# A change to a kernel

A Trainium2 kernel in Tile. Each change is traced through the code before it is run; then its result is given, and at the end why.

## The inputs

From the reference program:

~~~python
D_MODEL = 1024
BATCH = 1
SEQ = 128
DEPTH = 1
DEC_BATCH = 1
DEC_SEQ = 512
PAST_LEN = 256
GRID_W = 64
CHUNK = 128
N_RET_HEADS = 4
RET_DK = D_MODEL // 8
RET_DV = D_MODEL // 4
RET_QK = N_RET_HEADS * RET_DK
RET_V = N_RET_HEADS * RET_DV
N_SG_GROUPS = 4
SG_WIDTH = D_MODEL
SG_GROUP = SG_WIDTH // N_SG_GROUPS
D_FF = ((8 * D_MODEL // 3 + 127) // 128) * 128
N_MOD = 9
ROPE_THETA = 10000.0
EPS = 1e-6
IN_SIZES = (RET_QK, RET_QK, RET_V, RET_V, SG_WIDTH, SG_WIDTH, 2 * D_MODEL)
IN_WIDTH = sum(IN_SIZES)
IN_SPLITS = tuple(int(s) for s in np.cumsum(IN_SIZES)[:-1])
kernel_name = "hybrid_retention_gmlp_diffusion_step"
_first_inputs = setup_inputs
_narrow_inputs = setup_inputs
~~~

The reference program's inputs, by name, type and shape:

~~~text
x_prompt: float32 [1, 128, 1024]
x_sample: float32 [1, 512, 1024]
state_ret_fwd: float32 [1, 1, 4, 128, 256]
state_ret_bwd: float32 [1, 1, 4, 128, 256]
c: float32 [1, 1024]
c_ctx: float32 [1024]
w_ada: float32 [1, 1024, 9216]
b_ada: float32 [1, 9216]
g_norm: float32 [1, 6, 1024]
w_ffn1_in: float32 [1, 1024, 5632]
w_ffn1_out: float32 [1, 2816, 1024]
w_in: float32 [1, 1024, 7168]
ret_decay_logit: float32 [1, 2, 4]
g_ret: float32 [1, 1024]
w_ret_br: float32 [1, 1024, 1024]
g_sg: float32 [1, 1024]
b_sg: float32 [1, 1024]
w_sp: float32 [1, 4, 128, 128]
b_sp: float32 [1, 4, 128]
w_sg_br: float32 [1, 1024, 1024]
w_out: float32 [1, 1024, 1024]
w_ffn2_in: float32 [1, 1024, 5632]
w_ffn2_out: float32 [1, 2816, 1024]
~~~

## The kernel

This version passes the check below. Parts that the changes do not touch are left out, as marked.

~~~python
from collections import deque
from contextlib import ExitStack
import numpy as np
import concourse.bass as bass
import concourse.tile as tile
from concourse import mybir
from concourse._compat import with_exitstack
F32 = mybir.dt.float32
F32R = mybir.dt.float32r
I32 = mybir.dt.int32
BF16 = mybir.dt.bfloat16
AF = mybir.ActivationFunctionType
ALU = mybir.AluOpType
PSUM = bass.MemoryType.PSUM
# ... lines 15 to 25 stand in the diff
NAHEAD = 5
RING = 5
RAW = 3
PEP = (0, 1, 2, 4, 7)
COLS = {"A": (0, NA), "B": (NA, T)}
GROUPS = {"A": ((0, NA, 0),), "B": ((NA, LAT, 0), (LAT, T, 1))}
@with_exitstack
def hybrid_kernel(ctx, tc, xT, wada, smalls, win1, wout1, wgrp, wmix, win2, wout2,
                  s0f, s0b, gsg, bsg, wsp, bsp, rope, consts,
                  yT, nsf, nsb):
    nc = tc.nc
    ctx.enter_context(tc.manual_schedule())
    const = ctx.enter_context(tc.tile_pool(name="const", bufs=1))
    ring = ctx.enter_context(tc.tile_pool(name="ring", bufs=1))
    stat = ctx.enter_context(tc.tile_pool(name="stat", bufs=1))
    nrm = ctx.enter_context(tc.tile_pool(name="nrm", bufs=1))
    pm = ctx.enter_context(tc.tile_pool(name="pm", bufs=5, space=PSUM))
    px = ctx.enter_context(tc.tile_pool(name="px", bufs=3, space=PSUM))
    dram = ctx.enter_context(tc.tile_pool(name="dram", bufs=1, space=bass.MemoryType.DRAM))
# ... lines 45 to 98 stand in the diff
            else:
                hi, lo = (t[:, :w // P, where * P:(where + 1) * P] for t in (HH, HL))
            A.copy(hi, raw)
            (eng or (V if i % 2 else G)).tensor_tensor(lo, raw, r32(hi), op=ALU.subtract)
            wts[i] = (hi, lo)
            state["prep"] += 1
    def take(ahead=2, eng=None):
# ... lines 106 to 111 stand in the diff
    ones = const.tile([P, P], F32, name="ones")
    V.memset(ones, 1.0)
    mods = const.tile([P, 2, 72], F32, name="mods")
    small = const.tile([P, 152], F32, name="small")
    gn = small[:, 0:48].rearrange("p (i k) -> p i k", i=6)
    bada_s, gret_s, lgm = small[:, 48:120], small[:, 120:128], small[:, 128:136]
    cT = small[:, 136:152].rearrange("p (g k) -> p g k", g=2)
    sv = const.tile([P, 2, 6, KT], F32, name="sv")
    Dm = const.tile([P, NH, P], F32, name="Dm")
    Gfb = const.tile([P, NH, 2, P], F32, name="Gfb")
# ... lines 122 to 128 stand in the diff
    xscr = dram.tile([P, KT, T], F32, name="xscr")
    def newton_rsqrt(pool, dst, src, scale, tag):
        n = dst.shape[-1]
        v = pool.tile([P, 8], F32, tag="nv", name=f"nv{tag}", bufs=2)[:, :n]
        y = pool.tile([P, 8], F32, tag="ny", name=f"ny{tag}", bufs=2)[:, :n]
        t = pool.tile([P, 8], F32, tag="nt", name=f"nt{tag}", bufs=2)[:, :n]
        V.tensor_scalar(v, src, scale, EPS, op0=ALU.mult, op1=ALU.add)
        V.tensor_scalar(y.bitcast(I32), v.bitcast(I32), -0.5, float(0x5F3759DF), op0=ALU.mult, op1=ALU.add)
        V.tensor_scalar(v, v, -0.5, None, op0=ALU.mult)
        for it in range(3):
# ... lines 139 to 141 left out
            for b in range(n):
                c = slice(b, b + 1)
                V.scalar_tensor_tensor((dst if it == 2 else y)[:, c], t[:, c], 1.5, y[:, c], op0=ALU.add, op1=ALU.mult)
    def mm3(ps, w, h, ks, c0, c1, kk0=0, start=None, stop=None):
        whi, wlo = w
        hh, hl = h
        for n, k in enumerate(ks):
            wc = kk0 + n
            first = (n == 0) if start is None else (start and n == 0)
            last = (n == len(ks) - 1) if stop is None else (stop and n == len(ks) - 1)
            PE.matmul(ps, lhsT=whi[:, wc, :], rhs=hh[:, k, c0:c1], start=first, stop=False)
            PE.matmul(ps, lhsT=whi[:, wc, :], rhs=hl[:, k, c0:c1], start=False, stop=False)
            PE.matmul(ps, lhsT=wlo[:, wc, :], rhs=hh[:, k, c0:c1], start=False, stop=last)
    def tok_mm(ps, w, k, c):
        whi, wlo = w
        tk = slice(c * P, (c + 1) * P)
        PE.matmul(ps, lhsT=HH[:, k, tk], rhs=whi[:, k % 2, :], start=k == 0, stop=False)
        PE.matmul(ps, lhsT=HL[:, k, tk], rhs=whi[:, k % 2, :], start=False, stop=False)
        PE.matmul(ps, lhsT=HH[:, k, tk], rhs=wlo[:, k % 2, :], start=False, stop=k == KT - 1)
    class Norm:
# ... lines 162 to 168 left out
        def square(self, src, sq=None):
# ... lines 170 to 176 left out
        def add(self, sq, eng):
            if eng is PE:
                self.terms.append(sq)
            else:
                eng.tensor_tensor(self.acc, self.acc, sq, op=ALU.add)
        def colsum(self, cs=None):
            nb = self.n // P
            if cs is None:
                cs = px.tile([P, 512], F32, tag="px", name=f"cs{self.tag}")
# ... lines 186 to 190 left out
        def rsqrt(self):
            nb = self.n // P
# ... lines 193 to 197 left out
    def ntmp(pool, n, name):
        return pool.tile([P, NA], F32, tag="ntmp", name=name, bufs=5)[:, :n]
    def h_pre(pool, part, R, X, k, si, mi, tag, act=False):
        c0, c1 = COLS[part]
# ... lines 202 to 213 left out
        c0, c1 = COLS[part]
        eng.tensor_tensor(HL[:, k, c0:c1], hf, r32(HH[:, k, c0:c1]), op=ALU.subtract)
    def x_tile(pool, part, R, X, Y, k, si, tag):
        c0, c1 = COLS[part]
# ... lines 218 to 224 left out
    def ada_load(upto):
        while adas["dma"] < min(upto, 72):
            d = adas["dma"]
            if d < 16 and d % NWA >= WA:
                wa = (st_tiles + F1_tiles)[d % NWA - WA]
            else:
                wa = pa.tile([P, 1024], F32, tag="wa", name=f"wa{d}", bufs=WA)
# ... lines 232 to 236 left out
        V.tensor_tensor_reduce(out=jk, in0=adas[t], in1=cb[:, 0, :], scale=1.0, scalar=0.0,
                               op0=ALU.mult, op1=ALU.add, accum_out=mods[:, 0, ADA[t]:ADA[t] + 1])
    def ada_ctx(t):
        jk = pa.tile([P, 1024], BF16, tag="junk", name=f"junkc{t}", bufs=1)
        V.tensor_tensor_reduce(out=jk, in0=adas[t], in1=cb[:, 1, :], scale=1.0, scalar=0.0,
                               op0=ALU.mult, op1=ALU.add, accum_out=mods[:, 1, ADA[t]:ADA[t] + 1])
    def ada_step(n):
        for _ in range(n):
# ... lines 245 to 259 left out
    def mod_done(c):
        V.tensor_tensor(mods[:, :, c * 8:c * 8 + 8], mods[:, :, c * 8:c * 8 + 8],
                        bada_s[:, c * 8:c * 8 + 8].unsqueeze(1).to_broadcast([P, 2, 8]), op=ALU.add)
        if c in NORM_OF:
            i = NORM_OF[c]
            gb = gn[:, i, :].unsqueeze(1).to_broadcast([P, 2, KT])
            src = mods[:, :, c * 8:c * 8 + 8]
# ... lines 267 to 270 left out
    class Boundary:
        def __init__(self, X, Y, SRC, kt, accumulate, si, sn, mn, tag, spill=None, out=None, pre=()):
# ... lines 273 to 280 left out
        def run(self, script):
            for op in script.split():
                c, _, arg = op.partition(":")
                if c in "VG":
                    stream(state["prep"] + 1, ENG[c])
                elif c[0] in self.lead:
                    self.lead[c[0]](*([int(c[1:])] if c[1:] else []), *([int(x) for x in arg]))
                elif c[0] == "d":
                    self.pre[int(c[1])]()
                else:
                    p, k, e = c[1], c[2:3], c[3:]
                    getattr(self, "op_" + c[0])(p, *([int(k)] if k else []), *([ENG[e]] if e else []))
        def op_w(self, p, m, last=False):
# ... lines 294 to 302 left out
        def op_e(self, p, m):
            c0, c1 = COLS[p]
            y, ps = self.Y[:, m, c0:c1], self.t.pop(("m" + p, m))
            if self.accumulate:
                V.tensor_tensor(y, y, ps, op=ALU.add)
            else:
                A.copy(y, ps)
        def op_q(self, p, m):
            c0, c1 = COLS[p]
            self.t["q" + p, m] = self.n1[p].square(self.Y[:, m, c0:c1])
        def op_u(self, p, m, eng):
            self.n1[p].add(self.t.pop(("q" + p, m)), eng)
# ... lines 315 to 318 left out
        def op_s(self, p):
            self.n1[p].spread()
            if self.sn is not None:
                self.n2[p] = Norm(nrm, p, f"{self.tag}x{p}")
        def op_x(self, p, k):
            self.t["x" + p, k] = x_tile(nrm, p, self.n1[p].R, self.X, self.Y, k, self.si, self.tag)
        def op_p(self, p, k):
            c0, c1 = COLS[p]
            self.n2[p].square(self.X[:, k, c0:c1], self.t["x" + p, k])
        def op_y(self, p, k, eng):
            self.n2[p].add(self.t.pop(("x" + p, k)), eng)
        def op_o(self, p, k=None, single=False):
            c0, c1 = COLS[p]
            if k is None:
                SP.dma_start(self.spill[:, :, c0:c1], self.X[:, :, c0:c1])
# ... lines 334 to 339 stand in the diff
            self.n2[p].rsqrt()
        def op_S(self, p):
            self.n2[p].spread()
        def op_h(self, p, k, eng):
            self.t["h" + p, k] = h_pre(nrm, p, self.n2[p].R, self.X, k, self.sn, self.mn, self.tag, eng is A)
        def op_l(self, p, k, eng):
            h_post(p, self.t.pop(("h" + p, k)), k, eng)
        def op_z(self, p, k):
            for g0, g1, g in GROUPS[p]:
                y = self.Y[:, k, g0:g1]
                A.activation(y, y, AF.Copy, scale=sv[:, g, self.si, k:k + 1])
        def op_r(self, p):
            c0, c1 = COLS[p]
            r = self.t["r" + p] = self.n1[p].acc
            A.copy(r, self.n1[p].R[:, :c1 - c0])
        def op_g(self, p, k, eng):
            c0, c1 = COLS[p]
            y = self.Y[:, k, c0:c1]
            eng.tensor_tensor(y, y, self.n1[p].R[:, :c1 - c0] if eng is V else self.t["r" + p], op=ALU.mult)
        def op_f(self, p, k, eng):
            x = self.X[:, k, slice(*COLS[p])]
            eng.tensor_tensor(x, x, self.Y[:, k, slice(*COLS[p])], op=ALU.add)
    ENG = {"V": V, "G": G, "A": A, "P": PE, "s": True}
    H = (HH, HL)
# ... lines 364 to 370 stand in the diff
            A.activation(s, pa_, AF.Silu)
            V.tensor_tensor(s, s, pb_, op=ALU.mult)
            A.copy(hh[:, j, c0:c1], s)
            V.tensor_tensor(hl[:, j, c0:c1], s, r32(hh[:, j, c0:c1]), op=ALU.subtract)
        def blockB(f, j, w, later=False, free=False):
            psB = (px if free else pm).tile([P, 512], F32, tag="px" if free else "pm", name=f"pB{tag}{f}")
            def one():
                mm3(psB[:, 0:nb], w[0], H, range(KT), NA, T)
            def two():
                mm3(psB[:, nb:2 * nb], w[1], H, range(KT), NA, T)
                evac(f, j, "B", psB[:, :nb], psB[:, nb:2 * nb])
            if later:
                return [one, two]
# ... lines 384 to 390 stand in the diff
                pool, HID = opener()
                hh, hl = HID
                finish(lambda i: evac(i, i, "A", pss[2 * i][:, :NA], pss[2 * i + 1][:, :NA]))
                for i in range(2):
                    blockB(f + i, i, ws[2 * i:2 * i + 2], free=i == 0)
                    stream(state["use"] + 2 * i + 1)
                lead = list(zip(ws[4:], pss[4:]))
                f += 2
            while f < f1:
                pair = []
                for ab in "ab":
                    if lead:
                        pair.append(lead.pop(0))
                    else:
                        w, ps = take(), psum(f"p{ab}{tag}{f}")
                        mm3(ps[:, :NA], w, H, range(KT), 0, NA)
                        pair.append((w, ps))
                (wa, psa), (wb, psb) = pair
                evac(f, f - f0, "A", psa[:, :NA], psb[:, :NA])
                if defer and f == NF - 1:
                    state["hfree"] = True
                    deferred = blockB(f, f - f0, (wa, wb), True)
                else:
# ... lines 414 to 420 stand in the diff
                        c0, c1 = COLS[part]
                        ps = psum(f"po{tag}{p}{m}{part}")
                        mm3(ps[:, :c1 - c0], w, HID, range(f1 - f0), c0, c1)
                        if p == 0:
                            A.copy(Y[:, m, c0:c1], ps[:, :c1 - c0])
                        else:
# ... lines 427 to 432 stand in the diff
        d2 i dw2 d4 c0 c1 c2 q0 dw5 q1 q2 q3 c3 q4 q5 q6 d12 s1 T0:4 T1:48 d10 q7 A dx s0 T2 R G V T3:32 m0 h0
        m1 d3 s3 g0 H1 k0:0 V k0:1 dw1 g1 G k1:0 s2 T4:48 k0:2 V L6 L7 k1:1 m3 k1:2 h3 T5:8 k0:3 m2 k0:4 M7
        T8:48 H2 T9:24 l2 M6 k1:3 m4 h4 N1 g3 d16 L10 L11 N0 l4 m5 H5 k1:4 L12 M10 k2 N2 S6 L13 k3 k4 m6 M11
        T14:16 M12 S10 S7 S11 h6 M13 Y S13 T15:48 m7 Z h7 g5 b0 n5 b1 b2 S12 g6 n3 B0 b3 B1 g7 b4 B4 a5 B2 n6 C3
        k5 b6 k6 b7 C6 k7 C7 B5"""
    START2 = ""
    B1A = """
        V wA0 G mA0 G V eA0 wA2 qA0 V mA3 mA5 wA6 mA6 wA1 mA1 mA2 mA4 eA3 eA5 G eA6 qA5 uA5V eA2 eA1 qA3 qA2 qA1
        qA6 uA2V eA4 uA6G mA7 eA7 qA4 uA4G uA3G uA1G qA7 d0 uA7V cA nA G d1 sA xA2 xA3 xA0 xA5 G wB1 pA0 pA3 mB0
        yA3G mB1 mB4 eB1 xA1 pA5 pA1 pA2 xA4 eB0 xA6 xA7 pA6 qB0 pA4 yA5G yA2G yA1G eB4 yA6G pA7 yA7P wB3 wB5
        yA4P mB3 mB5 mB2 eB3 eB5 eB2 G qB4 qB3 qB2 qB1 qB5 uB3V uB5G uB2G uB4G CA NA mB6 eB6 V G qB6 uB6V SA
        hA0A mB7 uB1V eB7 lA0G qB7 uB7P hA1V lA1G hA2A lA2G cB nB k0:1 k0:2 k1:1 k1:2 sB k0:0 k2:2 k2:1 k1:0
        hA4A hA3A xB0"""
    B1B = """
# ... lines 447 to 450 left out
        k6:4 k7:4 oA oB V V E3 E4"""
    B2A = """
        V G V wA0 mA0 mA1 mA2 wA3 G eA1 mA3 wA4 eA0 G eA3 qA0 qA3 qA1 mA5 mA6 mA4 eA2 G eA6 eA5 eA4 qA4 qA2 mA7
        qA6 qA5 eA7 uA1V uA2V uA5V wB0 qA7 uA6V uA4V uA3V uA7V cA mB0 nA wB1 sA mB1 eB0 G xA0 xA2 G xA1 xA7 xA4
        xA3 wB5 pA0 eB1 pA2 pA1 yA1G yA2G mB5 mB3 xA6 xA5 pA4 qB0 eB5 mB2 pA7 eB3 pA3 qB1 eB2 pA6 qB2 pA5 yA4G
        uB1G mB4 yA6P yA3V yA7V yA5V V G G qB3 CA uB2V NA uB3V mB6 SA eB6 eB4 qB4 hA0V qB5 hA1V lA0V uB4G mB7
        uB5G lA1G qB6 G eB7 hA2V qB7 hA4A k0:0 uB6V lA2V uB7V k0:1 k0:2 k0:3 k1:3 k0:4 cB hA3A k1:2 k1:0 k1:4
        hA5A nB sB k2:2 lA5V xB2 xB0 xB4 lA3G lA4G xB3 pB0 k3:2 k2:3 k2:0 pB4 pB2 hA6A xB1 pB3 pB1 yB4G k3:3
        k1:1 k2:4 k4:2 k0:5 k2:1 yB1P k3:1 k3:4 yB2G yB3G lA6G xB6 xB7 xB5 k5:2 k3:0 k4:0 k4:4 k4:3 k1:5 k5:3
        pB7 pB6 pB5 yB6V yB5V hA7V yB7G lA7G k6:2 k2:5 CB k6:3 k5:4 k4:1 NB k7:2 SB k5:0 k7:3 k6:4 k5:1 k3:5
        k4:5 k6:1 k6:0 k7:1 k7:0 k5:5 k6:5 k7:5 k7:4"""
# ... lines 462 to 468 stand in the diff
        eB7 uB6V qB7 uB7P cB zB7 zB6 zB2 nB sB rB gB4G gB0V gB1V fB0V oB0s fB4G oB4s gB3V gB2V fB1G oB1s fB2V
        oB2s gB7V fB3G oB3s gB5V fB7G gB6V fB5V oB5s oB7s fB6V oB6s"""
    def decays(pool, dst):
        e = pool.tile([P, 8], F32, name="lg_e")
# ... lines 473 to 477 left out
        V.tensor_tensor(e, e, lgm, op=ALU.min)
        A.activation(e, e, AF.Exp)
        yield
        V.tensor_scalar(z, e, 2.0, None, op0=ALU.add)
        V.reciprocal(z, z)
        V.tensor_tensor(z, z, e, op=ALU.mult)
        V.tensor_tensor(z2, z, z, op=ALU.mult)
        V.memset(acc, 1.0 / 19)
        for n in (17, 15, 13, 11, 9, 7, 5, 3, 1):
            V.tensor_tensor(acc, acc, z2, op=ALU.mult)
            V.tensor_scalar(acc, acc, 1.0 / n, None, op0=ALU.add)
            if n in (15, 9):
                yield
        V.tensor_tensor(acc, acc, z, op=ALU.mult)
        V.tensor_scalar(lg, lgm, 0.0, None, op0=ALU.min)
        V.scalar_tensor_tensor(lg, acc, -2.0, lg, op0=ALU.mult, op1=ALU.add)
# ... lines 494 to 498 left out
        A.activation(gC, lg, AF.Exp, scale=float(P))
# ... lines 500 to 511 left out
        V.tensor_scalar(Gfb, Gfb, QS, None, op0=ALU.mult)
    with ExitStack() as es:
# ... lines 514 to 518 left out
        dst = pa.tile([P, 4, P], F32, name="dst")
# ... lines 520 to 527 left out
        pes = [px.tile([P, 512], F32, tag="px", name=f"adaps{i}") for i in range(2)]
        hfs, ws1, ps1, cps = {}, [], [], []
# ... lines 530 to 584 left out
        def o_k(k, us="01234"):
            for i in map(int, us):
                if len(ps1) == i:
                    ps1.append(psum(f"pAf1_{i}"))
                mm3(ps1[i][:, :NA], ws1[i], H, [k], 0, NA, kk0=k, start=k == 0, stop=k == KT - 1)
        OPS = {
            "c": o_c, "s": o_s, "q": o_q, "d": lambda *xs: [o_d(x) for x in xs], "T": o_T, "m": o_m, "S": o_S, "h": o_h, "H": lambda k: o_h(k, False), "b": o_b, "a": lambda k: o_b(k, True), "N": o_N, "k": o_k,
            "i": lambda: A.activation(cT, cT, AF.Silu),
            "V": lambda: ws1.append(take(0, V)),
            "G": lambda: ws1.append(take(0, G)),
            "L": ada_lat,
            "M": lambda t: G.tensor_tensor(adas[t], adas[t], cb[:, 1, :], op=ALU.mult),
            "X": ada_ctx,
            "l": lambda k: h_post("A", hfs[k], k, V),
            "g": lambda k: h_post("A", hfs[k], k, G),
            "B": lambda k: h_post("B", hfs[KT + k], k, G),
            "C": lambda k: h_post("B", hfs[KT + k], k, V),
            "n": lambda k: mod_first(k, 1),
            "A": lambda: (nxA.colsum(), nxA.rsqrt()), "R": nxA.spread,
            "Y": lambda: (nxB.colsum(pes[1][:, 256:512]), nxB.rsqrt()), "Z": nxB.spread,
        }
        def run(script):
            for op in script.split():
                arg = op[1:].split(":")
                OPS[op[0]](*([] if not arg[0] else [arg[0] if op[0] == "d" else int(arg[0])]), *arg[1:])
        def finish(evac):
            evac(0)
            evac(1)
# ... lines 613 to 619 stand in the diff
            cnt["n"] += 1
            if cnt["n"] == 1:
                cnt["dec"] = decays(pa, dst)
            next(cnt["dec"], None)
            if kind == 0:
                ada_step(2)
            elif cnt["n"] % 4:
                ada_step(1)
        def open_hidden():
# ... lines 629 to 635 stand in the diff
        state["nwx"] = 2
        b1 = Boundary(F0, F1, HID, kt, True, 1, 2, 3, "n1", spill=xscr, pre=deferred)
        g0 = range(state["use"], state["use"] + 5)
        state["use"] += 5
        pg0, pg1 = {}, {}
        def o_k0(k, *cs):
            for c in cs:
                if c not in pg0:
                    pg0[c] = psum(f"pg0{c}")
                tok_mm(pg0[c], wts[g0[k // 2]], k, c)
        def o_k1(k, *cs):
            for c in cs:
                if c not in pg1:
                    pg1[c] = psum(f"pg1{c}")
                tok_mm(pg1[c], wts[g0[4]], k, c)
        b1.lead = {"k": o_k0, "K": o_k1}
        b1.run(B1A)
    bg = deque()
    def bgrun(n=1):
        for _ in range(n):
            if bg:
                bg.popleft()()
    with tc.tile_pool(name="mix1", bufs=1, reuse_waits="tile") as ph:
        rp = ph.tile([P, 2, 4, 64], F32, name="rp")
        SP.dma_start(rp, rope)
        def head_evac(h):
            vs = {}
            def go(c, ps):
                if not vs:
                    vs["qk"] = ph.tile([P, NCK, 256], F32, tag="qk", name=f"qk{h}", bufs=1)
                A.copy(vs["qk"][:, c, :], ps[:, :256])
                vh, vl = vs[c] = [ph.tile([P, 256], F32R, tag="v" + x, name=f"v{x}{h}{c}", bufs=8) for x in "hl"]
                A.copy(vh, ps[:, 256:])
                if h == 0:
                    t = ntmp(nrm, 256, f"v{c}")
                    A.copy(t, ps[:, 256:])
                    G.tensor_tensor(vl, t, r32(vh), op=ALU.subtract)
                else:
                    V.tensor_tensor(vl, ps[:, 256:], r32(vh), op=ALU.subtract)
# ... lines 675 to 678 left out
        def head_tasks(h, v):
# ... lines 680 to 696 left out
            def s_kd():
                hi, lo = t["kd"] = [ph.tile([P, NCK, 2, P], F32R, tag=f"kd{i}", name=f"kd{h}{i}", bufs=1) for i in range(2)]
# ... lines 699 to 702 left out
            def s_tr(cs):
                def go():
                    ps = px.tile([P, 512], F32, tag="px", name=f"tr{h}{cs[0]}")
                    for n, c in enumerate(cs):
                        for j in range(2):
                            PE.transpose(ps[:, (2 * n + j) * P:(2 * n + j + 1) * P], qkv[:, c, j * P:(j + 1) * P], ident)
                    A.copy(t["qkT"][:, cs[0]:cs[-1] + 1].rearrange("p c j d -> p (c j d)"), ps[:, :len(cs) * 256])
# ... lines 710 to 715 left out
            def s_sc(cs):
                def go():
                    if "sT" not in t:
                        t["sT"] = [ph.tile([P, NCK, P], F32R, tag=f"sT{i}", name=f"sT{h}{i}", bufs=1) for i in range(2)]
                    ps = px.tile([P, 512], F32, tag="px", name=f"sc{h}{cs[0]}")
                    for n, c in enumerate(cs):
                        PE.matmul(ps[:, n * P:(n + 1) * P], lhsT=t["qkT"][:, c, 1, :], rhs=t["qkT"][:, c, 0, :], start=True, stop=True)
                    n = len(cs)
                    s = ntmp(nrm, n * P, f"sT{h}{cs[0]}").rearrange("p (c d) -> p c d", c=n)
                    hi, lo = (x[:, cs[0]:cs[0] + n, :] for x in t["sT"])
                    V.tensor_tensor(s, ps[:, :n * P].rearrange("p (c d) -> p c d", c=n),
                                    Dm[:, h, :].unsqueeze(1).to_broadcast([P, n, P]), op=ALU.mult)
                    A.copy(hi, s)
                    G.tensor_tensor(lo, s, r32(hi), op=ALU.subtract)
                return go
            def s_st(pairs):
                def go():
                    if "S" not in t:
                        t["S"] = ph.tile([P, 2, 3, 256], F32, tag="S", name=f"S{h}", bufs=1)
                    S = t["S"]
                    ps = px.tile([P, 512], F32, tag="px", name=f"ds{h}{pairs[0]}")
                    for n, (d, c) in enumerate(pairs):
                        mm3v(ps[:, n * 256:(n + 1) * 256], [x[:, c, d, :] for x in t["kd"]], v[c], True)
                    for n, (d, c) in enumerate(pairs):
                        pn = ps[:, n * 256:(n + 1) * 256]
                        if c == 4:
                            ns = ntmp(nrm, 256, f"ns{h}{d}")
                            A.copy(ns, pn)
                            SP.dma_start((nsf, nsb)[d][h], ns)
                            continue
                        to = c + 1 if d == 0 else c - 1
                        edge = 0 if d == 0 else 3
                        prev = t["st"][:, d, :] if c == edge else S[:, d, c - 1 + d, :]
                        V.scalar_tensor_tensor(S[:, d, to - 1 + d, :], prev, gC[:, d * NH + h:d * NH + h + 1], pn, op0=ALU.mult, op1=ALU.add)
                return go
            def s_pv(cs):
                def go():
                    if "rn" not in t:
                        t["rn"] = r32(ph.tile([P, NCK, 256], F32R, tag="kd0", name=f"rn{h}", bufs=1))
                    ps = px.tile([P, 512], F32, tag="px", name=f"pv{h}{cs[0]}")
                    for n, c in enumerate(cs):
                        o = ps[:, n * 256:(n + 1) * 256]
                        mm3v(o, [x[:, c, :] for x in t["sT"]], v[c], c == 4)
                        if c < 4:
                            sf = t["st"][:, 0, :] if c == 0 else t["S"][:, 0, c - 1, :]
                            sb = t["st"][:, 1, :] if c == 3 else t["S"][:, 1, c, :]
                            PE.matmul(o, lhsT=t["qs"][:, 0, c, :], rhs=sf, start=False, stop=False)
                            PE.matmul(o, lhsT=t["qs"][:, 1, c, :], rhs=sb, start=False, stop=True)
                    n = len(cs)
                    st6 = ph.tile([P, 2, 6], F32, tag="st6", name=f"st6{h}{cs[0]}", bufs=2)
                    mv = ph.tile([P, 2, 2], F32, tag="mv", name=f"mv{h}{cs[0]}", bufs=2)
                    for i in range(n):
                        V.bn_stats(st6[:, i, :], ps[:, i * 256:(i + 1) * 256])
                        V.bn_aggr(mv[:, i, :], st6[:, i, :])
                    rs = ph.tile([P, 2], F32, tag="rs2", name=f"rs{h}{cs[0]}", bufs=2)
                    newton_rsqrt(ph, rs[:, :n], mv[:, :n, 1], 1.0, f"pv{h}{cs[0]}")
                    for i, c in enumerate(cs):
                        V.tensor_scalar(t["rn"][:, c, :], ps[:, i * 256:(i + 1) * 256], mv[:, i, 0:1], rs[:, i:i + 1],
                                        op0=ALU.subtract, op1=ALU.mult)
                return go
            def s_rt(cs):
                def go():
                    n = len(cs)
                    ps = px.tile([P, 512], F32, tag="px", name=f"rt{h}{cs[0]}")
                    for a in range(2):
                        for i, c in enumerate(cs):
                            o = (a * n + i) * P
                            PE.transpose(ps[:, o:o + P], t["rn"][:, c, a * P:(a + 1) * P], ident)
                    A.copy(F0[:, 2 * h:2 * h + 2, cs[0] * P:(cs[-1] + 1) * P], ps[:, :2 * n * P].rearrange("p (a t) -> p a t", a=2))
# ... lines 785 to 790 left out
        ahead = {1: (wts[g0[4]], pg1)}
# ... lines 792 to 816 left out
        def vs_evac(j):
            def go(c, ps):
                o = VS[:, c, j * 512:(j + 1) * 512]
                A.activation(o, ps, AF.Gelu_apprx_tanh)
                V.bn_stats(vst[:, c, j, :], o)
# ... lines 822 to 825 left out
    with tc.tile_pool(name="mix2", bufs=1, reuse_waits="tile") as ph:
        ZH = ph.tile([P, KT, T], F32R, name="ZH")
        ZL = ph.tile([P, KT, T], F32R, name="ZL")
        Z = (ZH, ZL)
# ... lines 830 to 836 left out
        def load_gb(i):
            gb.append(ph.tile([P, 512], F32, tag="gb", name=f"gb{i}", bufs=2))
# ... lines 839 to 844 left out
        def ln_step(f, c):
            def go():
                o = VS[:, c, f * 512:(f + 1) * 512]
                V.tensor_scalar(o, o, vmv[:, c, 0:1], vrs[:, c:c + 1], op0=ALU.subtract, op1=ALU.mult)
                V.tensor_tensor(o, o, gb[2 * f], op=ALU.mult)
                G.tensor_tensor(o, o, gb[2 * f + 1], op=ALU.add)
                if f == 0 and c == NCK - 1:
                    load_gb(2)
                    load_gb(3)
            return go
        bg.extend(ln_step(f, c) for f in range(2) for c in range(NCK))
        def tmp640(name):
            return ph.tile([P, T], F32, tag="t640", name=name, bufs=3)
        def split(dst, m, s):
            A.copy(dst[0][:, m, :], s)
            V.tensor_tensor(dst[1][:, m, :], s, r32(dst[0][:, m, :]), op=ALU.subtract)
        def one(w, src, name, mid=None):
            psA = pm.tile([P, 512], F32, tag="pm", name=name + "A")
# ... lines 863 to 865 left out
            psB = pm.tile([P, 512], F32, tag="pm", name=name + "B")
# ... lines 867 to 875 left out
                ps = px.tile([P, 512], F32, tag="px", name=f"sp{m}{part}")
# ... lines 877 to 883 left out
        for m in range(KT):
            psA, psB = one(take(), H, f"u{m}")
# ... lines 886 to 892 left out
        for m in range(KT):
            w1, w2 = take(), take()
            g1 = one(w2, H, f"gs{m}", (lambda: sp_step(7)) if m == 0 else None)
            s1 = one(w1, Z, f"sg{m}")
            s = tmp640(f"ts{m}")
            for i, part in enumerate("AB"):
                c0, c1 = COLS[part]
                A.activation(s[:, c0:c1], g1[i], AF.Sigmoid)
                V.tensor_tensor(F1[:, m, c0:c1], s[:, c0:c1], s1[i], op=ALU.mult)
        for m in range(KT):
            g1 = one(take(), H, f"g{m}")
            s = tmp640(f"tg{m}")
            for i, part in enumerate("AB"):
                c0, c1 = COLS[part]
                A.activation(s[:, c0:c1], g1[i], AF.Silu)
            V.scalar_tensor_tensor(s, F0[:, m, :], gret_s[:, m:m + 1], s, op0=ALU.mult, op1=ALU.mult)
            split(Z, m, s)
        for m in range(KT):
            g1 = one(take(), H, f"gr{m}")
            for i, part in enumerate("AB"):
                c0, c1 = COLS[part]
                A.activation(F0[:, m, c0:c1], g1[i], AF.Sigmoid)
        for m in range(KT):
            r1 = one(take(), Z, f"rt{m}")
            s = tmp640(f"tr{m}")
            for i, part in enumerate("AB"):
                c0, c1 = COLS[part]
                V.tensor_tensor(s[:, c0:c1], F0[:, m, c0:c1], r1[i], op=ALU.mult)
# ... lines 921 to 930 stand in the diff
            for i in us:
                if len(ps2) == i:
                    ps2.append(psum(f"pAf2_{i}") if i < NAHEAD else px.tile([P, 512], F32, tag="px", name=f"pAf2_{i}"))
# ... lines 934 to 946 stand in the diff
        return np.ascontiguousarray(a.reshape(-1, P).T)
    def mtile(w):
        k, n = w.shape
        return w.reshape(k // P, P, n // P, P).transpose(2, 1, 0, 3).reshape(n // P, P, k)
    d = {}
    x = np.concatenate([inp["x_sample"][0], inp["x_prompt"][0]], axis=0)
    d["xT"] = x.T.reshape(KT, P, T).transpose(1, 0, 2)
    direct = np.isin(np.arange(72), [c * 8 + k for k in PEP for c in (0, 1)])[:, None, None]
    d["wada"] = np.where(direct, mtile(inp["w_ada"][0]), inp["w_ada"][0].T.reshape(72, P, 1024))
    d["smalls"] = np.concatenate([
        inp["g_norm"][0].reshape(48, P).T, feat(inp["b_ada"][0]), feat(inp["g_ret"][0]),
        np.broadcast_to(inp["ret_decay_logit"][0].reshape(1, 8), (P, 8)),
        feat(inp["c"][0]), feat(inp["c_ctx"])], axis=1)
    for i in (1, 2):
        w = inp[f"w_ffn{i}_in"][0]
        t = mtile(w)
        d[f"win{i}"] = t.reshape(2, NF, P, 1024).transpose(1, 0, 2, 3).reshape(2 * NF, P, 1024)
        d[f"wout{i}"] = mtile(inp[f"w_ffn{i}_out"][0])
# ... lines 965 to 968 left out
    d["wgrp"] = np.stack([g.reshape(4, 2, P, 512).transpose(0, 2, 1, 3).reshape(4, P, 1024) for g in grp])
# ... lines 970 to 972 left out
    d["wmix"] = np.concatenate([u, np.stack([sg, gs], axis=1).reshape(16, P, 1024), gt, gr, rb, wo])
# ... lines 974 to 987 left out
        np.eye(P, dtype=f32), P - 1 - j, j, j, j,
# ... lines 989 to 993 left out
def kernel(**inputs):
# ... lines 995 to 999 left out
    for name in _INS:
        a = host[name]
        arrays[f"in_{name}_dram"] = a
        args.append(nc.dram_tensor(f"in_{name}_dram", a.shape, mybir.dt.from_np(a.dtype), kind="ExternalInput").ap())
    for i, shape in enumerate(_OUTS):
        args.append(nc.dram_tensor(f"out_{i}_dram", shape, F32, kind="ExternalOutput").ap())
# ... lines 1006 to 1008 left out
    yT, nsf, nsb = (np.asarray(r.results[0][f"out_{i}_dram"]) for i in range(3))
# ... lines 1010 to 1012 left out
~~~

## The check

Each version is built for the chip and then run in the instruction-level simulator with its race detector on. The run must end, and the outputs must be finite and agree with the reference within bounds. A version can fail by a data race, a semaphore race, a deadlock, NaN or inf, wrong values, a read of memory that it has not written, or a refusal by the build. The simulator fills memory that was never written with NaN and refuses most reads of bytes that still belong to an earlier tile. Tile gives a tile its slot at its first write; tiles of one tag take their slots in the order in which the code first writes them, while other ready work may be reordered; a deadlock over slots is found when the kernel is built.

## Change 1, to the kernel above

~~~diff
--- before.py
+++ after.py
@@ -15,11 +15,13 @@
 P = 128
 KT = 8
 T = 640
+HT = T // 2
 NA = 384
 LAT = 512
 DFF = 2816
 NF = DFF // P
-PARTS = ((0, 5), (5, 10), (10, 16), (16, 22))
+PARTS1 = ((0, 5), (5, 10), (10, 16), (16, 22))
+PARTS2 = ((0, 4), (4, 8), (8, 12), (12, 15), (15, 18), (18, 22))
 NH = 4
 NCK = 5
 EPS = 1e-6
@@ -45,54 +47,125 @@
     V, A, G, PE, SP = nc.vector, nc.scalar, nc.gpsimd, nc.tensor, nc.sync
     def r32(ap):
         return ap.bitcast(F32)
-    order = []
-    def ffn_order(win, wout, defer):
-        for p, (f0, f1) in enumerate(PARTS):
+    src, steps, last = [], [], []
+    def plain(ap, w, j, where=None):
+        steps.append(("plain", len(src), w, j, where))
+        last.append(len(steps) - 1)
+        src.append((ap, w))
+    def seven(apa, apb):
+        for n in range(7):
+            steps.append(("seven", len(src), n))
+        last.extend([len(steps) - 1] * 2)
+        src.extend([(apa, KT * P), (apb, KT * P)])
+    def ffn_order(win, wout, parts, defer, split):
+        for p, (f0, f1) in enumerate(parts):
             for f in range(f0, f1):
+                if f >= split:
+                    seven(win[2 * f], win[2 * f + 1])
+                    continue
                 for ab in range(2):
-                    order.append((win[2 * f + ab], KT * P, P, None))
+                    plain(win[2 * f + ab], KT * P, P)
             for m in range(KT):
                 where = None
-                if p == len(PARTS) - 1:
+                if p == len(parts) - 1:
                     if defer:
                         where = None if m < 3 else "wx" if m >= 6 else m - 3
-                    elif m >= RING:
-                        where = "wx"
-                order.append((wout[m, :, f0 * P:f1 * P], (f1 - f0) * P, P, where))
-    ffn_order(win1, wout1, True)
+                    else:
+                        where = "half"
+                plain(wout[m, :, f0 * P:f1 * P], (f1 - f0) * P, P, where)
+    ffn_order(win1, wout1, PARTS1, True, NF)
     for g in range(6):
         for u in range(4):
-            order.append((wgrp[g, u], KT * P, 512, None))
+            plain(wgrp[g, u], KT * P, 512)
     for i in range(56):
-        order.append((wmix[i], KT * P, P, "wx" if i >= 48 + RING else None))
-    ahead2 = len(order) + NAHEAD
-    ffn_order(win2, wout2, False)
-    order[ahead2] = order[ahead2][:3] + ("wx",)
+        plain(wmix[i], KT * P, P, "wx" if i >= 48 + RING else None)
+    ahead2 = len(steps) + NAHEAD
+    ffn_order(win2, wout2, PARTS2, False, PARTS2[0][1])
+    steps[ahead2] = steps[ahead2][:4] + ("wx",)
+    more_raw = next(s[1] for s in steps if s[0] == "seven")
     raws, wts = {}, {}
-    state = {"dma": 0, "prep": 0, "use": 0, "hfree": False, "cap": NAHEAD}
+    state = {"dma": 0, "prep": 0, "use": 0, "hfree": False, "cap": NAHEAD, "half": None}
     def load(upto):
-        while state["dma"] < min(upto, max(NAHEAD, state["prep"] + RAW), state["cap"]):
+        while state["dma"] < min(upto, state["cap"], len(src)):
             i = state["dma"]
-            src, w, _, _ = order[i]
+            if i >= NAHEAD and last[i - RAW - (i >= more_raw + RAW)] >= state["prep"]:
+                return
+            ap, w = src[i]
             if RAW <= i < NAHEAD:
                 raw = F1_tiles[5 - NAHEAD + i]
+            elif i >= more_raw and (i - more_raw) % (RAW + 1) == RAW:
+                raw = state["sv"].tile([P, KT * P], F32, tag="raw", name=f"raw{i}", bufs=1)
             else:
                 raw = ring.tile([P, KT * P], F32, tag="raw", name=f"raw{i}", bufs=RAW)
-            SP.dma_start(raw[:, :w], src)
+            SP.dma_start(raw[:, :w], ap)
             raws[i] = raw
             state["dma"] += 1
+    owners = []
+    def ring_free(i):
+        if steps[i][0] == "plain" and steps[i][4] not in (None, "half"):
+            return True
+        if state["half"] is not None and (steps[i][0] == "seven" or steps[i][4] == "half"):
+            return True
+        return len(owners) < RING or not any(x in wts for x in owners[-RING])
+    def ring_pair(name):
+        owners.append([])
+        return [ring.tile([P, KT * P], F32R, tag="w" + x, name=f"w{x}{name}", bufs=RING) for x in ("hi", "lo")]
+    def half_slot(i, w):
+        if state["half"] is None:
+            state["half"] = pair = ring_pair(f"s{i}")
+            o = 0
+        else:
+            pair, o, state["half"] = state["half"], 512, None
+        owners[-1].append(i)
+        return [x[:, o:o + w].rearrange("p (k j) -> p k j", j=P) for x in pair]
+    S7 = {"add": (None, "V", "V", None, "G", None, "G"), "lo": ("V", "V", "V", "G", "V", "G", "V")}
+    def seven_step(i, r, n):
+        wa, wb = raws[r], raws[r + 1]
+        a11, a12, a21, a22 = wa[:, :512], wa[:, 512:], wb[:, :512], wb[:, 512:]
+        def add(dst, x, y):
+            ENG[S7["add"][n]].tensor_tensor(dst, x, y, op=ALU.add)
+            return dst
+        if n == 0:
+            s = a11
+        elif n == 1:
+            s = state["s1"] = add(state["sv"].tile([P, 512], F32, tag="s1", name=f"s1_{i}", bufs=1), a21, a22)
+        elif n == 2:
+            s = state["s2"] = add(state["sv"].tile([P, 512], F32, tag="s2", name=f"s2_{i}", bufs=1), state["s1"], a11)
+        elif n == 3:
+            s = a12
+        elif n == 4:
+            s = add(a21, a21, a11)
+        elif n == 5:
+            s = a22
+        else:
+            s = add(a12, a12, state["s2"])
+        s = s.rearrange("p (k j) -> p k j", j=P)
+        hi, lo = half_slot(i, 512)
+        A.copy(hi, s)
+        ENG[S7["lo"][n]].tensor_tensor(lo, s, r32(hi), op=ALU.subtract)
+        if n == 6:
+            del raws[r], raws[r + 1]
+        return hi, lo
     def stream(upto, eng=None):
-        while state["prep"] < min(upto, len(order)):
-            load(len(order))
+        while state["prep"] < min(upto, len(steps)):
+            load(len(src))
             i = state["prep"]
-            _, w, j, where = order[i]
+            kind, r, *more = steps[i]
+            if kind == "seven":
+                wts[i] = seven_step(i, r, *more)
+                state["prep"] += 1
+                continue
+            w, j, where = more
             if isinstance(where, int) and not state["hfree"]:
                 return
             view = lambda t: t[:, :w].rearrange("p (k j) -> p k j", j=j)
-            raw = view(raws.pop(i))
-            if where is None:
-                hi = view(ring.tile([P, KT * P], F32R, tag="whi", name=f"whi{i}", bufs=RING))
-                lo = view(ring.tile([P, KT * P], F32R, tag="wlo", name=f"wlo{i}", bufs=RING))
+            raw = view(raws.pop(r))
+            if where == "half":
+                hi, lo = half_slot(i, w)
+            elif where is None:
+                state["half"] = None
+                hi, lo = map(view, ring_pair(i))
+                owners[-1].append(i)
             elif where == "wx":
                 hi = view(state["wx"].tile([P, KT * P], F32R, tag="wxh", name=f"whi{i}", bufs=state["nwx"]))
                 lo = view(state["wx"].tile([P, KT * P], F32R, tag="wxl", name=f"wlo{i}", bufs=state["nwx"]))
@@ -106,6 +179,11 @@
         i = state["use"]
         state["use"] += 1
         stream(i + 1 + ahead, eng)
+        return wts.pop(i)
+    def take_seven(i, ahead=8):
+        stream(i + 1)
+        while state["prep"] < min(i + 1 + ahead, len(steps)) and ring_free(state["prep"]):
+            stream(state["prep"] + 1)
         return wts.pop(i)
     cst = const.tile([P, P + 4], F32, name="cst")
     ident, dv = cst[:, 0:P], cst[:, P:P + 4]
@@ -122,7 +200,8 @@
     kdv = const.tile([P, NH, 2], F32, name="kdv")
     gC = const.tile([P, 2 * NH], F32, name="gC")
     F0 = stat.tile([P, KT, T], F32, name="F0")
-    F1 = stat.tile([P, KT, T], F32, name="F1")
+    f1_cm = tc.tile_pool(name="pf1", bufs=1)
+    F1 = f1_cm.__enter__().tile([P, KT, T], F32, name="F1")
     F1_tiles = [F1.rearrange("p k t -> p (k t)")[:, i * 1024:(i + 1) * 1024] for i in range(5)]
     HH = stat.tile([P, KT, T], F32R, name="HH")
     HL = stat.tile([P, KT, T], F32R, name="HL")
@@ -334,6 +413,9 @@
             else:
                 k0 = k if single else k - 1
                 SP.dma_start(self.out[:, k0:k + 1, c0:c1], self.X[:, k0:k + 1, c0:c1])
+        def op_j(self, p):
+            c0, c1 = COLS[p]
+            SP.dma_start(self.X[:, :, c0:c1], self.spill[:, :, c0:c1])
         def op_C(self, p):
             self.n2[p].colsum()
         def op_N(self, p):
@@ -364,7 +446,7 @@
     nb = T - NA
     def psum(name):
         return pm.tile([P, 512], F32, tag="pm", name=name)
-    def ffn(opener, Y, tag, lead, bgs, defer=False):
+    def ffn(opener, Y, tag, lead, bgs, parts, defer=False):
         def evac(f, j, part, pa_, pb_):
             c0, c1 = COLS[part]
             s = ntmp(nrm, c1 - c0, f"s{tag}{f}{part}")
@@ -384,7 +466,7 @@
             one()
             two()
         deferred = []
-        for p, (f0, f1) in enumerate(PARTS):
+        for p, (f0, f1) in enumerate(parts):
             f = f0
             if p == 0:
                 ws, pss, finish = lead
@@ -414,7 +496,7 @@
                     blockB(f, f - f0, (wa, wb))
                 bgs(0)
                 f += 1
-            if p < len(PARTS) - 1:
+            if p < len(parts) - 1:
                 for m in range(KT):
                     w = take()
                     for part in "AB":
@@ -427,6 +509,154 @@
                             V.tensor_tensor(Y[:, m, c0:c1], Y[:, m, c0:c1], ps[:, :c1 - c0], op=ALU.add)
                     bgs(1)
         return f1 - f0, HID, deferred
+    def right_forms(pool, h):
+        hh, hl = h
+        q = KT // 2
+        th = [pool.tile([P, q, HT], F32R, name=f"th{n}") for n in range(4)]
+        tl = [pool.tile([P, q, HT], F32R, name=f"tl{n}") for n in range(4)]
+        todo = []
+        def make(k):
+            t = {}
+            def block(name, kk, c, eng):
+                def go():
+                    t[name] = pool.tile([P, HT], F32, tag="b" + name, name=f"b{name}{k}", bufs=2 if name in ("11", "22") else 1)
+                    eng.tensor_tensor(t[name], r32(hh[:, kk, c * HT:(c + 1) * HT]), r32(hl[:, kk, c * HT:(c + 1) * HT]), op=ALU.add)
+                return go
+            def form(n, f, to, x, y, eng):
+                def go():
+                    a, b = t[x], t[y]
+                    if f:
+                        V.scalar_tensor_tensor(t[to], a, -1.0, b, op0=ALU.mult, op1=ALU.subtract)
+                    else:
+                        V.tensor_tensor(t[to], a, b, op=ALU.subtract)
+                    A.copy(th[n][:, k, :], t[to])
+                    eng.tensor_tensor(tl[n][:, k, :], t[to], r32(th[n][:, k, :]), op=ALU.subtract)
+                return go
+            return [block("11", k, 0, V), block("12", k, 1, G), block("22", q + k, 1, V), form(2, 0, "22", "22", "12", V),
+                    form(0, 0, "12", "11", "12", V), form(1, 1, "11", "22", "11", V), block("21", q + k, 0, G),
+                    form(3, 1, "21", "11", "21", V)]
+        for k in range(q):
+            todo += make(k)
+        right = [(lambda k, n=n: (th[n][:, k, :], tl[n][:, k, :])) for n in range(4)]
+        at = lambda kk, c: lambda k: (hh[:, kk + k, c * HT:(c + 1) * HT], hl[:, kk + k, c * HT:(c + 1) * HT])
+        return [at(0, 0), right[0], right[1], at(q, 0), right[2], right[3], at(q, 1)], todo
+    def ffn7(HID, Y, tag, lead, open_forms, tasks, parts):
+        hh, hl = HID
+        ws, pss, finish = lead
+        NE = len(ws)
+        def run_tasks(n):
+            for _ in range(n):
+                if tasks:
+                    tasks.popleft()()
+        def put(j, c0, c1, s):
+            A.copy(hh[:, j, c0:c1], s)
+            V.tensor_tensor(hl[:, j, c0:c1], s, r32(hh[:, j, c0:c1]), op=ALU.subtract)
+        def evac(j, part, pa_, pb_):
+            c0, c1 = COLS[part]
+            s = ntmp(nrm, c1 - c0, f"s{tag}{j}{part}")
+            A.activation(s, pa_, AF.Silu)
+            V.tensor_tensor(s, s, pb_, op=ALU.mult)
+            put(j, c0, c1, s)
+        def out_part(p, n):
+            for m in range(KT):
+                w = take()
+                for part in "AB":
+                    c0, c1 = COLS[part]
+                    ps = psum(f"po{tag}{p}{m}{part}")
+                    mm3(ps[:, :c1 - c0], w, HID, range(n), c0, c1)
+                    if p == 0:
+                        A.copy(Y[:, m, c0:c1], ps[:, :c1 - c0])
+                    else:
+                        V.tensor_tensor(Y[:, m, c0:c1], Y[:, m, c0:c1], ps[:, :c1 - c0], op=ALU.add)
+                    run_tasks(3)
+        f0, f1 = parts[0]
+        pairs = list(zip(ws, pss))
+        finish(lambda i: evac(i, "A", pss[2 * i][:, :NA], pss[2 * i + 1][:, :NA]))
+        forms = close = None
+        for j in range(f1 - f0):
+            if j >= 2:
+                while len(pairs) < 2 * j + 2:
+                    w, ps = take(), psum(f"p{tag}{j}{len(pairs) % 2}")
+                    mm3(ps[:, :NA], w, H, range(KT), 0, NA)
+                    pairs.append((w, ps))
+                evac(j, "A", pairs[2 * j][1][:, :NA], pairs[2 * j + 1][1][:, :NA])
+            psB = (px if j == 0 else pm).tile([P, 512], F32, tag="px" if j == 0 else "pm", name=f"pB{tag}{j}")
+            for i in range(2):
+                mm3(psB[:, i * nb:(i + 1) * nb], pairs[2 * j + i][0], H, range(KT), NA, T)
+                run_tasks(2)
+            evac(j, "B", psB[:, :nb], psB[:, nb:2 * nb])
+            if j < 2:
+                stream(state["use"] + 2 * j + 1)
+            if 2 * j + 2 == NE:
+                forms, close = open_forms()
+        out_part(0, f1 - f0)
+        run_tasks(len(tasks))
+        for i in [i for i in wts if i < state["use"]]:
+            del wts[i]
+        def seven(f, j):
+            X, Yb, Z = {}, {}, {}
+            t = {}
+            base = state["use"]
+            state["use"] += 7
+            def prod(n, box, name, first):
+                whi, wlo = take_seven(base + n)
+                if first:
+                    box[0] = psum(f"{name}{tag}{f}")[:, :HT]
+                ps = box[0]
+                for k in range(KT // 2):
+                    hi, lo = forms[n](k)
+                    PE.matmul(ps, lhsT=whi[:, k, :], rhs=hi, start=first and k == 0, stop=False, skip_group_check=True)
+                    PE.matmul(ps, lhsT=whi[:, k, :], rhs=lo, start=False, stop=False, skip_group_check=True)
+                    PE.matmul(ps, lhsT=wlo[:, k, :], rhs=hi, start=False, stop=k == KT // 2 - 1, skip_group_check=True)
+            def tmp(name):
+                t[name] = ntmp(nrm, HT, f"{name}{tag}{f}")
+                return t[name]
+            def q0():
+                prod(0, X, "X", True)
+                A.copy(tmp("p1"), X[0])
+            def q1():
+                prod(1, Z, "Z", True)
+            def q2():
+                prod(2, X, "X", False)
+                A.copy(tmp("u2"), X[0])
+            def q3():
+                prod(3, Yb, "Y", True)
+                s = tmp("s1")
+                V.tensor_tensor(s, t["p1"], Yb[0], op=ALU.add)
+                A.activation(s, s, AF.Silu)
+            def q4():
+                prod(4, X, "X", False)
+                A.copy(tmp("u3"), X[0])
+                V.tensor_tensor(tmp("b2"), t["u3"], Z[0], op=ALU.add)
+            def q5():
+                prod(5, X, "X", False)
+                V.scalar_tensor_tensor(t["s1"], X[0], -1.0, t["s1"], op0=ALU.mult, op1=ALU.mult)
+                put(j, 0, HT, t["s1"])
+            def q6():
+                prod(6, Z, "Z", False)
+                V.tensor_tensor(t["u2"], t["u2"], Z[0], op=ALU.add)
+                A.activation(t["u2"], t["u2"], AF.Silu)
+                V.scalar_tensor_tensor(t["b2"], t["b2"], -1.0, t["u2"], op0=ALU.mult, op1=ALU.mult)
+                put(j, HT, T, t["b2"])
+            return q0, q1, q2, q3, q4, q5, q6
+        for p, (f0, f1) in enumerate(parts):
+            if p == 0:
+                continue
+            held = ()
+            for f in range(f0, f1):
+                q = seven(f, f - f0)
+                q[0]()
+                for g in held:
+                    g()
+                for g in q[1:5]:
+                    g()
+                held = q[5:]
+            for g in held:
+                g()
+            if p < len(parts) - 1:
+                out_part(p, f1 - f0)
+        close()
+        return f1 - f0
     WA = 2
     NWA = 12
     START1 = """
@@ -462,7 +692,7 @@
     B2B = """
         hB1V hB7V hB0A hB2V hB3V hB4A lB2V lB3V lB0V hB5V lB7G lB1G hB6V lB6V lB4G E1 E0 lB5G"""
     B3 = """
-        G V mA1 G V eA1 G G mA0 eA0 qA0 mA3 mA2 mA5 mA4 eA2 eA4 eA5 mA6 eA3 mA7 qA5 qA3 qA1 qA4 zA3 zA4 zA0 uA3V
+        G V mA1 G V eA1 G G mA0 eA0 G V jA jB qA0 mA3 mA2 mA5 mA4 eA2 eA4 eA5 mA6 eA3 mA7 qA5 qA3 qA1 qA4 zA3 zA4 zA0 uA3V
         eA6 eA7 uA1G uA4G qA6 qA2 uA2G uA5V uA6V zA2 zA6 qA7 uA7V mB0 mB1 cA mB3 mB4 nA eB0 eB3 eB1 sA rA zA7
         qB0 zA1 qB1 mB2 mB5 mB6 eB4 gA4V fA4V gA3V fA3G gA2G fA2G gA6V fA6G uB1V gA7V fA7G gA0G fA0G eB2 eB5 qB3
         zA5 zB1 qB2 zB0 qB5 qB4 zB3 gA5V fA5V uB4V gA1G fA1G oA7 oA1 oA5 oA3 eB6 uB5V uB3V uB2V mB7 qB6 zB5 zB4
@@ -613,7 +843,7 @@
             run(START2)
             SP.dma_start(dst.rearrange("p n j -> p (n j)"), consts[:, P + 4:5 * P + 4])
             adas["use"] = 16
-            state["cap"] = len(order)
+            state["cap"] = len(src)
         run(START1)
         cnt = {"n": 0}
         def bgs(kind):
@@ -629,7 +859,7 @@
             st_cm.__exit__(None, None, None)
             p = es.enter_context(tc.tile_pool(name="ffn1", bufs=1, reuse_waits="tile"))
             return p, (p.tile([P, 6, T], F32R, name="hidh1"), p.tile([P, 6, T], F32R, name="hidl1"))
-        kt, HID, deferred = ffn(open_hidden, F1, "f1", (ws1, ps1, finish), bgs, True)
+        kt, HID, deferred = ffn(open_hidden, F1, "f1", (ws1, ps1, finish), bgs, PARTS1, True)
         ada_step(72)
         ada_cm.__exit__(None, None, None)
         state["wx"] = es.enter_context(tc.tile_pool(name="wx1", bufs=1, side="right", reuse_waits="tile"))
@@ -921,10 +1151,13 @@
             V.tensor_tensor(s, s, F1[:, m, :], op=ALU.add)
             split(H, m, s)
     with ExitStack() as es:
-        state["wx"], state["nwx"] = es.enter_context(tc.tile_pool(name="wx2", bufs=1, reuse_waits="tile")), 3
+        ph = es.enter_context(tc.tile_pool(name="ffn2", bufs=1, side="right", reuse_waits="tile"))
+        state["sv"] = es.enter_context(tc.tile_pool(name="sv", bufs=1, side="right", reuse_waits="tile"))
+        wx_cm = tc.tile_pool(name="wx2", bufs=1, side="right", reuse_waits="tile")
+        state["wx"], state["nwx"] = wx_cm.__enter__(), 3
         SP.dma_start(F1[:, :, 0:NA], xscr[:, :, 0:NA])
         SP.dma_start(F1[:, :, NA:T], xscr[:, :, NA:T])
-        b2 = Boundary(F1, F0, H, KT, False, 3, 4, 6, "n3")
+        b2 = Boundary(F1, F0, H, KT, False, 3, 4, 6, "n3", spill=xscr)
         first, ps2 = state["use"], []
         state["use"] += NAHEAD + 1
         def o_k2(k, *us):
@@ -934,13 +1167,24 @@
                 mm3(ps2[i][:, :NA], wts[first + i], H, [k], 0, NA, kk0=k, start=k == 0, stop=k == KT - 1)
         b2.lead = {"k": o_k2}
         b2.run(B2A)
-        ph = es.enter_context(tc.tile_pool(name="ffn2", bufs=1, reuse_waits="tile"))
-        HID = (ph.tile([P, 6, T], F32R, name="hidh2"), ph.tile([P, 6, T], F32R, name="hidl2"))
+        HID = (ph.tile([P, 4, T], F32R, name="hidh2"), ph.tile([P, 4, T], F32R, name="hidl2"))
+        tasks = deque()
         def finish2(evac):
             b2.lead["E"] = evac
             b2.run(B2B)
-        kt, _, _ = ffn(lambda: (ph, HID), F0, "f2", ([wts[first + i] for i in range(NAHEAD + 1)], ps2, finish2), lambda kind: None)
-        b3 = Boundary(F1, F0, HID, kt, True, 5, None, None, "n5", out=yT)
+            b2.run("oA oB")
+            f1_cm.__exit__(None, None, None)
+        def open_forms():
+            wx_cm.__exit__(None, None, None)
+            cm = tc.tile_pool(name="forms", bufs=1, reuse_waits="tile")
+            fm = cm.__enter__()
+            forms, todo = right_forms(fm, H)
+            tasks.extend(todo)
+            return forms, lambda: cm.__exit__(None, None, None)
+        kt = ffn7(HID, F0, "f2", ([wts[first + i] for i in range(NAHEAD + 1)], ps2, finish2), open_forms, tasks, PARTS2)
+        fx = es.enter_context(tc.tile_pool(name="pf1b", bufs=1, reuse_waits="tile"))
+        X2 = fx.tile([P, KT, T], F32, name="X2")
+        b3 = Boundary(X2, F0, HID, kt, True, 5, None, None, "n5", spill=xscr, out=yT)
         b3.run(B3)
 def _layout(inp):
     def feat(a):
~~~

### Trace

1. Hunks in order.
- Constants: `HT` = 320; `PARTS1` is the old split, `PARTS2` is (4,4,4,3,3,4).
- `order` becomes `src` (DMA sources), `steps` (preparations) and `last`. The `load` guard changes, and a fourth raw tile appears in `sv`.
- `ring_free`, `ring_pair`, `half_slot`, `seven_step`, `take_seven`: tags `whi`/`wlo`, with two 512-column halves per slot.
- F1 moves from `stat` to its own pool `pf1`. `op_j` reloads X from `spill`.
- `ffn` takes `parts`. `right_forms` and `ffn7` are new, using tags `pm`, `px`, `ntmp`, `b11`..`b22`, `th`, `tl`.
- B3 gains `G V jA jB`. `cap` becomes `len(src)`.
- Last block: `ffn2`, `sv`, `wx2` on the right; `oA oB`; F1 closed; `forms` opened and closed; `X2` in `pf1b`.

2. Raw slots. Does the guard match the ring order? Before `more_raw` = m, `last[i - 3] >= prep` returns, which is the old `prep + RAW`. At i=5 it asks for step 2, while the ring holds 0,1,2, so it is conservative. The ring order after m is m, m+1, m+2, m+4, m+5, m+6, m+8. For m+4 the ring tile three back in that order is m, which is i-4, and the guard uses `last[i-4]`. m+7 in `sv` follows m+3, also i-4. m+3 itself needs `last[m-1] < prep`, that is, all `wout2` tiles of part 0 prepared, by which time `state["sv"]` exists. Both raws of a pair: at step 0 of pair r, r+1 needs `last` of r-2 or r-3, already prepared. No stall.

3. Step values. n=0: a11; 1: s1=a21+a22; 2: s2=s1+a11; 3: a12; 4: a21+a11, in place after n=1 read a21; 5: a22; 6: a12+s2, after n=3 read a12. `s1` and `s2` have one buffer each; the next pair rewrites them after n=2 and n=6 of this one.

4. Forms. `22` = B22-B12 = T3; `12` = B11-B12 = -T1; `11` = -T3-B11 = -T2; `21` = T2-B21 = T4. Each in-place write follows the other reader of the old value (`form(2)` reads `12` before `form(0)` rewrites it).

5. Does the product algebra close? X0 = a11·B11. Z = -s1·T1. X2 = X0 - s2·T2. Y = a12·B21, so `s1` = p1+Y = gate, left half. X4 = X2 + (a21+a11)·T3. With top blocks negated this is Winograd's -U3, so X5 = X4 + a22·T4 = -C21 and the -1.0 gives up·silu(gate). `b2` = X4+Z = -C22. u2 + (Z + s4·B22) is the right gate, and the final -1.0 restores C22. `put` covers 0:320 and 320:640. The values are right with no host sign change.

6. PSUM. X, Z and Y are separate `pm` tiles of 320 fp32, one bank each. Only the first product sets `start`; later ones add because the bits remain set, and no other group enters the bank. Reading X between products is a synchronised partial read, which the Trainium skill's PSUM page allows. VectorE reads at most one PSUM tensor in each added op. `skip_group_check` suits resumption after `stop`.

7. Slots over the hold. Order is X,Z,Y,X',Z',Y'. Y' is the sixth tile on 5 slots and is first written in q3', after Y's last read in q3 and after held q5. `ntmp`: p1,u2,s1,u3,b2,p1' with 5 buffers; p1 ended in q3. u2' comes after held q6, and so does u3'. This closes; for the last f, held work runs before `out_part`.

8. Ring in part 0. Tiles 0..4 fill the ring and 5 is in `wx`. j=0 reads 0,1, then `stream(use+1)` prepares 6 in slot 0. j=1 reads 2,3, then 7,8 go to slots 1,2. j=2 finishes 4 and 5, and `2 * j + 2 == NE` closes wx2 after its last reader. j=3: `take` 7 prepares 9 in slot 3. Output m0 prepares 10 in slot 4; m1 prepares 11 in 6's slot, already read.

9. Ring in seven parts. `owners[-RING]` is exactly the pair the next allocation displaces. The current step is still in `wts` while looking ahead, because the pop follows the loop. Held steps 5,6 stay in `wts`, so their slot is not displaced. Three-f parts have 21 steps; the odd half is abandoned by `state["half"] = None`. `out_part` looks two ahead, using three full slots. Stale entries go in `del wts[i]` before the first `take_seven`. No cycle.

10. Last outputs. Part (18,22) has w=512, fitting `o:o + w`. Eight outputs occupy four pairs. B3 now has eight stream ops, enough even with none prepared earlier; surplus ones stop at `len(steps)`. `op_w` and `op_m` bodies are left out.

11. F1's life. B2B's last `hB` ops precede `oA oB`, and the pool closes after. Are there stale bytes under `forms`? Its writes wait on F1's readers through `reuse_waits="tile"`. xscr is a Tile DRAM tile, so the earlier load, new store and `jA jB` reload are ordered. `jA jB` precede every `f` and `o` in B3; X2 is fully written first. The `lead` keys have no `o`, so dispatch reaches `op_o`.

12. Pool nesting: on the right ffn2, sv, wx2, with wx2 leaving first. On the left pf1 leaves, then forms enters and leaves, then pf1b. Stack order holds.

13. Space. Old tail: 20480 F1 + 24576 wx + 30720 HID = 75776. New: 20480+20480+8192+24576 = 73728, then forms 40960+7680 = 48640, plus 28672 = 77312. Growth is 1536 bytes over the old tail. Shared pools visible: ring 53248, stat 61440, ntmp 7680 and roughly 9000 const, giving about 208.7 KB against about 212,800. The Norm tiles are left out, so the total cannot be formed; `op_r` copying R to `acc` for GpSimd suggests R is in PSUM, leaving about 2.6 KB of accumulators, which would fit.

14. Tasks: 32 closures; j=3 runs 4 and `out_part` up to 48, then the rest are flushed. Every form is written before `forms[n](k)` is read.

15. Weighing. No fault was found. The riskiest access is the ring reuse under held products, closed by `not any(x in wts for x in owners[-RING])`. Residual doubt lies in the tight space sum and hidden Boundary lines. The forecast is a pass.

Verdict before the run: it passes the check (chance of passing: 77 in 100).

### Result

The version passed the check.

## Why change 1 passed

A near version deadlocked:

~~~text
DeadlockException: Deadlock detected!
Tile whi205_12560 (needed by I-12562, InstTensorCopy from kernel.py::164) is waiting for a slot of tag 'whi' of pool 'ring' (bufs=5); all of that tag's slots are held by whi200_12456, whi201_12475, whi202_12495, whi203_12517, whi204_12539.
Tile raw189_12693 (needed by I-12694, InstDMACopy from kernel.py::100) is waiting for a slot of tag 'raw' of pool 'ring' (bufs=3); all of that tag's slots are held by raw185_12493, raw186_12515, raw188_12558.
If the tiles on a line above must be live at the same time, raise bufs= for their tag or give some of them another tag.
  line 1236, in kernel: with tile.TileContext(nc) as tc:
~~~

From that version to this one:

~~~diff
--- before.py
+++ after.py
@@ -101,5 +101,13 @@
             raws[i] = raw
             state["dma"] += 1
+    owners = []
+    def ring_free(i):
+        if steps[i][0] == "plain" and steps[i][4] not in (None, "half"):
+            return True
+        if state["half"] is not None and (steps[i][0] == "seven" or steps[i][4] == "half"):
+            return True
+        return len(owners) < RING or not any(x in wts for x in owners[-RING])
     def ring_pair(name):
+        owners.append([])
         return [ring.tile([P, KT * P], F32R, tag="w" + x, name=f"w{x}{name}", bufs=RING) for x in ("hi", "lo")]
     def half_slot(i, w):
@@ -109,4 +117,5 @@
         else:
             pair, o, state["half"] = state["half"], 512, None
+        owners[-1].append(i)
         return [x[:, o:o + w].rearrange("p (k j) -> p k j", j=P) for x in pair]
     S7 = {"add": (None, "V", "V", None, "G", None, "G"), "lo": ("V", "V", "V", "G", "V", "G", "V")}
@@ -157,4 +166,5 @@
                 state["half"] = None
                 hi, lo = map(view, ring_pair(i))
+                owners[-1].append(i)
             elif where == "wx":
                 hi = view(state["wx"].tile([P, KT * P], F32R, tag="wxh", name=f"whi{i}", bufs=state["nwx"]))
@@ -171,6 +181,8 @@
         stream(i + 1 + ahead, eng)
         return wts.pop(i)
-    def take_seven(i):
-        stream(i + 7)
+    def take_seven(i, ahead=8):
+        stream(i + 1)
+        while state["prep"] < min(i + 1 + ahead, len(steps)) and ring_free(state["prep"]):
+            stream(state["prep"] + 1)
         return wts.pop(i)
     cst = const.tile([P, P + 4], F32, name="cst")
@@ -580,4 +592,6 @@
         out_part(0, f1 - f0)
         run_tasks(len(tasks))
+        for i in [i for i in wts if i < state["use"]]:
+            del wts[i]
         def seven(f, j):
             X, Yb, Z = {}, {}, {}
~~~

The easiest place to break is the lookahead in the seven-product part, where full output tiles follow half tiles.

Counting `steps`, part 1 of the second FFN has halves 172 to 199 and output tiles 200 to 207. In the near version `take_seven` ran `stream(i + 7)`. At 198 that prepared up to 204, filling all five `whi` slots with 200 to 204. At 199, in `q6`, it also wrote the copy of 205, which needs 200's slot. Tile 200 is read only in `out_part`, whose products need all of HID. The last HID column is made by `q6`'s Silu and `put`, written after the 205 copy on the same scalar engine. Under `tc.manual_schedule()` that order presumably stands, so the cycle closes. The message shows exactly 205 waiting on 200 to 204. raw189 waiting behind raw185, the source of step 205, is a consequence.

Here `ring_free(204)` finds `owners[-RING]` equal to [198, 199]. Step 199 stays in `wts` until the loop ends, so lookahead stops at 203. `out_part` prepares 204 at its third `take`, after that pair's readers are written. The rule comes from the code and the message: under `tc.manual_schedule()`, a weight copy must not wait for a slot whose reader depends on later work of the copying engine.

On a chip. No chip run of this version is shown, and a pass in the simulator leaves that open.

The trace in hindsight. The forecast was right. Step 9 decided it: `owners[-RING]` is the pair the next allocation displaces, and the current step stays in `wts`. It argued from held steps 5 and 6 and did not follow the turn from halves to full tiles 200 to 205, where the near version stuck; the same test closes that. It also left the unconditional `stream(i + 1)` unchecked.

The recount agrees on 32 closures, eight stream ops, 77312 and 1536 bytes.

Step 10 left `op_w` and `op_m` unseen, and step 13 guessed that R is in PSUM and sized the accumulators. The pass settles that the build finds space and the Boundary script runs in the simulator; it does not prove where R lies.

To carry over. When weight preparation runs ahead into a fixed ring under `tc.manual_schedule()`, find for each new tile the reader of the slot it displaces, and check that this reader does not depend on work written later on the engine that makes the tile, especially where half-slot tiles give way to full-slot ones.
